# A change to a kernel

A Trainium2 kernel in raw Bass. Each change is traced through the code before it is run; then its result is given, and at the end why.

## The inputs

From the reference program:

~~~python
D_MODEL = 2048
BATCH = 1
SEQ = 256
DEPTH = 1
DEC_BATCH = 8
DEC_SEQ = 4
PAST_LEN = 2048
PAGE_SIZE = 128
N_MEM = 256
D_MIX = D_MODEL
D_A = D_MIX // 4
D_B = D_MIX // 4
D_C = D_MIX // 2
CONV_A_WIDTH = 31
S5_GROUP = 16
S5_GROUPS = D_B // S5_GROUP
S5_STATE = 64
SSD_HEAD_DIM = 64
SSD_HEADS = D_C // SSD_HEAD_DIM
SSD_GROUPS = 2
SSD_HPG = SSD_HEADS // SSD_GROUPS
SSD_STATE = 128
SSD_CONV_WIDTH = 4
SSD_CHUNK = 128
D_XBC = D_C + 2 * SSD_GROUPS * SSD_STATE
D_IN = 2 * D_A + D_B + D_C + D_XBC + SSD_HEADS
IN_SPLITS = (D_A, 2 * D_A, 2 * D_A + D_B, 2 * D_A + D_B + D_C, 2 * D_A + D_B + D_C + D_XBC)
XA_HEADS = 4
XA_HEAD_DIM = D_MODEL // XA_HEADS
D_FF = 5504
FFN_CONV_WIDTH = 3
EPS = 1e-6
kernel_name = "hymba_style_conv_s5_ssd_hybrid_step"
~~~

The reference program's inputs, by name, type and shape:

~~~text
x_prompt: float32 [1, 256, 2048]
x_sample: float32 [8, 4, 2048]
mem_prompt: float32 [1, 256, 2048]
cache_mem_k: float32 [1, 8, 256, 4, 512]
cache_mem_v: float32 [1, 8, 256, 4, 512]
state_conv_a: float32 [1, 8, 30, 512]
state_s5_re: float32 [1, 8, 32, 64]
state_s5_im: float32 [1, 8, 32, 64]
state_conv_c: float32 [1, 8, 3, 1536]
state_ssd: float32 [1, 8, 16, 64, 128]
state_ffn_conv: float32 [1, 8, 2, 5504]
norm_mix_w: float32 [1, 2048]
w_in: float32 [1, 2048, 4112]
conv_a_w: float32 [1, 31, 512]
conv_a_b: float32 [1, 512]
ln_a_w: float32 [1, 512]
ln_a_b: float32 [1, 512]
s5_lam_re: float32 [1, 32, 64]
s5_lam_im: float32 [1, 32, 64]
s5_log_dt: float32 [1, 32]
s5_b_re: float32 [1, 32, 64, 16]
s5_b_im: float32 [1, 32, 64, 16]
s5_c_re: float32 [1, 32, 16, 64]
s5_c_im: float32 [1, 32, 16, 64]
s5_d: float32 [1, 512]
s5_glu_w: float32 [1, 512, 512]
s5_glu_b: float32 [1, 512]
conv_c_w: float32 [1, 4, 1536]
conv_c_b: float32 [1, 1536]
ssd_dt_bias: float32 [1, 16]
ssd_a_log: float32 [1, 16]
ssd_d: float32 [1, 16]
ssd_norm_w: float32 [1, 1024]
w_out: float32 [1, 2048, 2048]
norm_xa_w: float32 [1, 2048]
norm_mem_w: float32 [1, 2048]
xa_wq: float32 [1, 2048, 2048]
xa_wk: float32 [1, 2048, 2048]
xa_wv: float32 [1, 2048, 2048]
xa_wo: float32 [1, 2048, 2048]
norm_ffn_w: float32 [1, 2048]
ffn_w_gate: float32 [1, 2048, 5504]
ffn_w_up: float32 [1, 2048, 5504]
ffn_conv_w: float32 [1, 3, 5504]
ffn_conv_b: float32 [1, 5504]
ffn_w_down: float32 [1, 5504, 2048]
final_norm_w: float32 [2048]
~~~

## The kernel

This version passes the check below. Parts that the changes do not touch are left out, as marked.

~~~python
import math
from contextlib import ExitStack
import concourse.bass as bass
from concourse import mybir
F32 = mybir.dt.float32
F32R = mybir.dt.float32r
ALU = mybir.AluOpType
ACT = mybir.ActivationFunctionType
AX = mybir.AxisListType
P = 128
D = 2048
KT = D // P
NP, NB, NL = 256, 8, 4
NS = NB * NL
T = NP + NS
GW = 512
GM = GW // P
SLABS = 8
D_IN = 4112
WA = 31
HA = WA - 1
UP = HA + NP
US = HA + NL
# ... lines 24 to 28 left out
NH, HP, NST = 16, 64, 128
YT = NH * HP // P
XH, XD = 4, 512
NM = 256
MT = NM // P
FF = 5504
FT = FF // P
EPS = 1e-6
# ... lines 37 to 42 left out
GROUP_DT = 8 * GW
# ... lines 44 to 50 stand in the diff
                  ("dt_rows", 1), ("u_done", 8), ("conv_a", 4), ("conv_c_taps", 12)),
    "dve_mixers": (("centred", 4), ("conf_read", 1), ("conf_scaled", 4), ("cat_a", 4), ("tok_read", 3),
# ... lines 53 to 59 stand in the diff
for series, kinds in SERIES.items():
    before = 0
    for kind, count in kinds:
# ... lines 63 to 67 left out
    def step(self, ins):
        ins.then_inc(self.sem, 1)
        self.n = self.n + 1
    def sync(self):
        self.eng.wait_ge(self.sem, self.n)
    def link(self, ins):
        self.step(ins)
        self.sync()
def hymba_step(nc, I, O):
    ctx = ExitStack()
    sems = {}
    def S(name):
        name = PLACE.get(name, (name, 0))[0]
        if name not in sems:
            sems[name] = ctx.enter_context(nc.semaphore(name))
        return sems[name]
    def at(name, count):
        return S(name), count + PLACE.get(name, (name, 0))[1]
    def alloc(stack, name, shape, dt=F32):
        return stack.enter_context(nc.sbuf_tensor(name, shape, dt))
    with ctx:
        def sb(name, shape, dt=F32):
            return alloc(ctx, name, shape, dt)
        ident = sb("ident", [P, P])
# ... lines 92 to 96 left out
        gsel = sb("gsel", [P, 2])
# ... lines 98 to 108 stand in the diff
        pairs = sb("pairs", [P, 2])
        gcol_b = sb("gcol_b", [P, 4])
        def col(base):
            return prm[:, base:base + 1]
        C_MIX, C_XA, C_MEM, C_FFN, C_FIN, C_CAB, C_LNW, C_LNB, C_S5D, C_GLB, C_SNW, C_CCB = \
            0, 16, 32, 48, 64, 80, 84, 88, 92, 96, 100, 108
        C_LR, C_LI, C_LDT, C_CCW, C_SSDD = 120, 136, 152, 168, 216
        C_CAW = 224
        lev = ExitStack()
        th = alloc(lev, "th", [P, 4, T])
        alloc(lev, "cat_hi_room", [P, 4, T])
# ... lines 120 to 125 stand in the diff
        lev = ExitStack()
        xtok = alloc(lev, "xtok", [P, 3, D])
        lev.close()
        lev = ExitStack()
# ... lines 130 to 132 left out
        lev = ExitStack()
        mtok = alloc(lev, "mtok", [P, MT, D])
# ... lines 135 to 141 left out
        mixers = ExitStack()
        lev = ExitStack()
# ... lines 144 to 150 stand in the diff
        zs = alloc(mixers, "zs", [P, YT, T])
        xc = alloc(mixers, "xc", [P, 12, T])
        wdt = alloc(mixers, "wdt", [P, KT, NH])
        dtr = alloc(mixers, "dtr", [NH, 3, T])
        tokT = alloc(mixers, "tokT", [P, 9, NH])
# ... lines 156 to 159 left out
        lev = ExitStack()
# ... lines 161 to 169 left out
        lev = ExitStack()
        va = alloc(lev, "va", [P, 4, T])
# ... lines 172 to 177 left out
        bT = alloc(lev, "bT", [P, 2, 4, P])
        cT = alloc(lev, "cT", [P, 2, 4, P])
        up = alloc(lev, "up", [P, 4, UP + NB * US])
# ... lines 181 to 187 left out
        lev = ExitStack()
        xdt = alloc(lev, "xdt", [P, 3, NH * HP])
        xds = alloc(lev, "xds", [P, NH * HP])
        btok = alloc(lev, "btok", [P, 3, 2, NST])
        cb = alloc(lev, "cb", [P, 2, 2, P])
        cbs = alloc(lev, "cbs", [NS, 2, NS])
        pvT = alloc(lev, "pvT", [P, NH * HP])
        ecl = alloc(lev, "ecl", [P, NH])
# ... lines 196 to 199 left out
        s0 = alloc(lev, "s0", [P, 2, NB, NST])
        s0T = alloc(lev, "s0T", [P, NB, P])
# ... lines 202 to 204 left out
        lev = ExitStack()
        qm = alloc(lev, "qm", [P, KT, NB, NS])
        lev.close()
        whi = sb("whi", [P, 2, 1024], F32R)
        wlo = sb("wlo", [P, 2, 1024], F32R)
        lev = ExitStack()
# ... lines 211 to 224 left out
        lev = ExitStack()
# ... lines 226 to 230 left out
        lev = ExitStack()
# ... lines 232 to 239 left out
        ahi = alloc(lev, "ahi", [P, 2, T], F32R)
        alo = alloc(lev, "alo", [P, 2, T], F32R)
        lev.close()
        lev = ExitStack()
# ... lines 244 to 246 left out
        CACHE_SLOT = [c % 4 for c in range(2 * NB - 1)] + [0]
# ... lines 248 to 260 left out
        B = [ctx.enter_context(nc.psum_tensor(f"bank{i}", [P, 512], F32)) for i in range(8)]
        def v3(ap, n):
            return ap.rearrange("p (a b) -> p a b", b=n)
        def vsplit(ap, n):
            return ap.rearrange("p (a b) -> p a b", a=n)
        def up_sample(t):
            return v3(up[:, t, UP:UP + NB * US], US)
# ... lines 268 to 271 left out
        NA = 8 * 8
        NKV = 8 * 8
        NS_B = NA + NKV
        G_OUT, G_Q, G_O, G_FF = 0, 4, 8, 12
# ... lines 276 to 278 left out
        NB_DOWN = NG_B * 8
        DG = 8
# ... lines 281 to 283 left out
        TOKENS_AT, STATES_AT, CB_AT, SSD_AT, SSD_HALF, SSD_STEP, GATE_AT = 1, 6, 9, 12, 3, 6, 60
        K_TURN_AT = (10, 17, 29, 35)
# ... lines 286 to 291 left out
        def ssd_at(y, first):
            j, r = divmod(y - first, SSD_STEP)
            return j if r == 0 and 0 <= j < YT else None
# ... lines 295 to 299 left out
        def slab_dst(slot, width):
            return raw[:, slot, 0:2 * width].rearrange("p (k n) -> p k n", k=2)
        def wait_raw(eng, fill, slot):
            eng.wait_ge(*at(f"raw_loaded{slot}", 16 * (fill + 1)))
        def wait_used_A(eng, sl):
            if sl < 0:
                return
            if sl < NA:
                g, r = divmod(sl, 8)
                eng.wait_ge(*at("in_slab" if r < 7 else "in_acc", 7 * g + r + 1 if r < 7 else 4 * (g + 1)))
            else:
                g, r = divmod(sl - NA, 8)
                eng.wait_ge(*at("kv_slab" if r < 7 else "kv_acc", 7 * g + r + 1 if r < 7 else 2 * (g + 1)))
        def wait_used_B(eng, g, r):
            if r < 0:
                g, r = g - 1, r + 8
            if isinstance(g, int) and g < 0:
                return
            if r < 7:
                eng.wait_ge(*at("b_slab", 7 * g + (r + 1)))
            elif isinstance(g, int) and g >= NG_B - 2:
                eng.wait_ge(*at("b_acc", 4 * (NG_B - 2) + FTAIL * (g - NG_B + 3)))
            else:
                eng.wait_ge(*at("b_acc", 4 * g + 4))
# ... lines 324 to 331 left out
        def _(sp):
# ... lines 333 to 353 left out
            for g, cg_ in enumerate(GORDER):
                for s in range(8):
                    sl = 8 * g + s
# ... lines 357 to 369 left out
            for g in range(8):
                w = I["xa_wk"][0] if g < 4 else I["xa_wv"][0]
                for s in range(8):
                    sl = NA + 8 * g + s
                    wait_used_A(sp, sl - 4)
                    sp.dma_start(slab_dst(sl % 4, GW), slab_src(w, s, (g % 4) * GW, GW))\
                      .then_inc(S(f"raw_loaded{sl % 4}"), 16)
            def split_group(w, g, c0, width=GW, between=None):
                for s in range(8):
                    if between:
# ... lines 380 to 385 stand in the diff
                      .then_inc(S(f"raw_loaded{s % 4}"), 16)
            def four_groups(w, g0):
                loop(sp, 4, lambda i: split_group(w, g0 + i, i * GW))
# ... lines 389 to 564 left out
        def _(pe):
            def mm(out, l, r, start=True, stop=True):
                return pe.matmul(out, lhsT=l, rhs=r, start=start, stop=stop)
# ... lines 568 to 677 left out
            def hook_in(x):
# ... lines 679 to 737 left out
                if x == CONF_AT:
                    conf_sum("conv_a", va, 6)
                if x == CONF_AT + 2:
# ... lines 741 to 761 stand in the diff
                for q3 in range(3):
                    for c in range(3):
                        w = P if c < 2 else NS
                        q = pe.transpose(B[4][0:w, (q3 * 3 + c) * NH:(q3 * 3 + c + 1) * NH],
                                         dtr[:, q3, c * P:c * P + w], ident[0:NH, 0:NH])
                q = mm(B[4][:, 256:256 + NH], ones[0:NH, :], diag[:, :])
                q.then_inc(S("tok_mm"), 1)
            def token_rows(c):
                w = P if c < 2 else NS
                pe.wait_ge(*at("conv_c", 12))
# ... lines 772 to 778 stand in the diff
                        q = pe.transpose(bk[0:w, t * P:(t + 1) * P], xc[:, 4 * hf + t, c * P:c * P + w], ident[:, :])
                    q.then_inc(S("x_t"), 1)
                bk = B[5]
                if c > 0:
                    pe.wait_ge(*at("btok", c))
# ... lines 784 to 786 left out
            def c_b():
                for c in range(2):
                    for g in range(2):
                        mm(B[6][:, (2 * c + g) * P:(2 * c + g + 1) * P], xc[:, 8 + g, c * P:(c + 1) * P],
                           xc[:, 10 + g, c * P:(c + 1) * P])
                for g in range(2):
                    q = mm(B[7][0:NS, g * NS:(g + 1) * NS], xc[:, 8 + g, NP:T], xc[:, 10 + g, NP:T])
                q.then_inc(S("cb_mm"), 1)
            def chunk_state(c):
                pe.wait_ge(*at("xds", c + 1))
                pe.wait_ge(*at("btok", 3))
                if c == 0:
                    pe.wait_ge(*at("xdt", 6))
                else:
                    pe.wait_ge(*at("st_read", 2))
                for g in range(2):
                    q = mm(B[2 + g][:, :], btok[:, c, g, :], xds[:, g * 512:(g + 1) * 512])
                q.then_inc(S("st_mm"), 1)
            def final_state():
                pe.wait_ge(*at("st_read", 4))
                for j in range(YT):
                    q = pe.transpose(B[2 + j // 4][:, (j % 4) * P:(j % 4 + 1) * P], xds[:, j * P:(j + 1) * P], ident[:, :])
                q.then_inc(S("st_mm"), 1)
# ... lines 810 to 827 stand in the diff
                        q.then_inc(S("kv_slab"), 1)
# ... lines 829 to 842 left out
            def ssd_a(j):
# ... lines 844 to 891 left out
            def gate_sums():
                for g in range(2):
                    pe.wait_ge(*at("gate_sq", g + 1))
                    if g == 0:
# ... lines 896 to 901 stand in the diff
                    token_rows(y - TOKENS_AT - 2)
                if y in (STATES_AT, STATES_AT + 1):
# ... lines 904 to 911 left out
                if j is not None:
                    if j == 0:
                        pe.wait_ge(*at("xds", 3))
                    ssd_a(j)
                j = ssd_at(y, SSD_AT + SSD_HALF)
                if j is not None:
                    ssd_b(j)
                if y == GATE_AT:
# ... lines 920 to 932 stand in the diff
                        for kk in range(2):
# ... lines 934 to 940 stand in the diff
# ... lines 941 to 1100 left out
            for half in range(2):
                base = half * FT
                def down(f, j, first, last):
                    pe.wait_ge(*at("w_lo", NB_DOWN + base + f + 1))
                    pe.wait_ge(*at("a_lo", base + f + 1))
                    slot = (NB_DOWN + base + j) % 2
# ... lines 1107 to 1113 stand in the diff
                with pe.Fori(1, FT // 4) as i:
# ... lines 1115 to 1149 left out
        def _(sc_):
# ... lines 1151 to 1178 left out
            row_load(rows[0:124, 2, :], I["conv_a_w"][0].rearrange("w (t p) -> (w t) p", p=P))
# ... lines 1180 to 1185 stand in the diff
            sc_.wait_ge(*at("s5_arg", 2))
            a(sc[:, 6, :], sc[:, 4, :], ACT.Sin, scale=0.5).then_inc(S("s5_sin"), 1)
# ... lines 1188 to 1197 left out
            def in_evac(g):
                for m in range(GM):
                    sc_.wait_ge(*at("in_acc", 4 * g + m + 1))
                    bk = B[m]
# ... lines 1202 to 1273 left out
            for r in range(5):
# ... lines 1275 to 1290 left out
                else:
                    for i, n_ in enumerate(("re", "im")):
                        sc_.dma_start(O[f"p_s5_{n_}"][0, 0].rearrange("(j a) p -> j (a p)", a=2),
                                      exa(r)[0:SJ, 0, i * P:(i + 1) * P]).then_inc(S("st_s5"), 16)
                        sc_.dma_start(O[f"s_s5_{n_}"][0].rearrange("b (j a) p -> (b j) (a p)", a=2),
                                      exa(r)[:, 1, i * P:(i + 1) * P]).then_inc(S("st_s5"), 16)
# ... lines 1297 to 1331 stand in the diff
                    sc_.wait_ge(*at("st_kv", 16 * 8))
                if g >= 4:
                    sc_.wait_ge(*at("k_t", 2 * (g - 4) + 2))
                for t in range(MT):
                    sc_.wait_ge(*at("kv_acc", 2 * g + t + 1))
                    a(vtok[:, t, (g % 4) * GW:(g % 4 + 1) * GW], B[t][:, :], ACT.Copy).then_inc(S("kv_read"), 1)
                for t in range(MT):
                    sc_.wait_ge(*at("kv_read", 2 * g + t + 1))
                    sc_.dma_start((O["p_mem_k"] if g < 4 else O["p_mem_v"])[0, 0][t * P:(t + 1) * P, g % 4, :],
                                  vtok[:, t, (g % 4) * GW:(g % 4 + 1) * GW]).then_inc(S("st_kv"), 16)
            def k_turned(g):
                for i in range(2):
# ... lines 1344 to 1350 stand in the diff
                for h in range(2):
                    sc_.wait_ge(*at("seg", 6 * j + 3 * h + 2))
# ... lines 1353 to 1358 stand in the diff
                    sc_.wait_ge(*at("s0_decayed", j))
# ... lines 1360 to 1362 left out
                for i in range(2):
# ... lines 1364 to 1366 left out
                    a(s0T[:, 4 * i:4 * i + 4, :], v3(B[6 + i][:, :], P), ACT.Copy).then_inc(S("s0_T"), 1)
            def ssd_b(j):
# ... lines 1369 to 1402 stand in the diff
            def groups_1_to_3(g0, after_slab):
# ... lines 1404 to 1418 left out
            def first_group_after_norm(n, g, w_col, x_name):
                split(g, 0)
                split(g, 1)
                for k in range(12, KT):
                    h_hi(w_col, x_name, k)
# ... lines 1424 to 1430 stand in the diff
            groups_1_to_3(G_Q, lambda s: None)
# ... lines 1432 to 1586 left out
        def _(v):
# ... lines 1588 to 1845 left out
            def s5_gated():
# ... lines 1847 to 1851 left out
                        gate_lo(m - 1)
# ... lines 1853 to 1867 stand in the diff
                if t == 1:
                    v.wait_ge(*at("mem_sq", 2))
                    ts(msum[:, 2:4], msum[:, 0:2], 1.0 / D, EPS, ALU.mult, ALU.add).then_inc(S("mem_v"), 1)
                    v.wait_ge(*at("mem_s", 1))
                    v.reciprocal(msum[:, 4:6], msum[:, 2:4]).then_inc(S("mem_v"), 1)
                if t == 2:
                    s5_gated()
            def conv_c(t):
                v.wait_ge(*at("tap_c", 2 * t + 2))
                for w in range(1, WC):
                    wc = col(C_CCW + 12 * w + t)
                    me.step(stt(xc[:, t, 0:NP], xb(t)[:, w:w + NP], wc, xc[:, t, 0:NP], ALU.mult, ALU.add))
                    vs = vsplit(xc[:, t, NP:T], NB)
                    q = stt(vs, xbr_sample(t)[:, :, w:w + NL], wc, vs, ALU.mult, ALU.add)
                    if w < WC - 1:
# ... lines 1883 to 1922 stand in the diff
                    tt(v3(xdt[0:w, c, hf * 512:(hf + 1) * 512], HP), v3(B[2 + hf][0:w, :], HP),
# ... lines 1924 to 1956 stand in the diff
                    if j > 0:
                        v.wait_ge(*at("y_mm", 2 * (j - 1) + h + 1))
                    for c in range(2):
                        stt(dec[:, h, c * P:(c + 1) * P], B[2 + h][:, c * P:(c + 1) * P],
# ... lines 1961 to 1972 stand in the diff
                    part = s0[:, j % 2, 4 * i:4 * i + 4, :]
# ... lines 1974 to 1979 stand in the diff
                tt(wlo[:, s % 2, wsl], raw[:, s % 4, wsl], whi[:, s % 2, wsl].bitcast(F32), ALU.subtract)\
                    .then_inc(S("w_lo"), 1)
# ... lines 1982 to 2015 left out
            def first_group_after_norm(n, g, w_col, name, evac, meanwhile=None):
# ... lines 2017 to 2025 left out
                v.tensor_scalar(rstd[:, :], B[4][:, 0:T], 1.0 / D, EPS, ALU.mult, ALU.add)\
                    .then_inc(S("norm_v"), 1)
# ... lines 2028 to 2055 stand in the diff
            groups_1_to_3(G_Q, q_scale, lambda s: None)
# ... lines 2057 to 2132 left out
            def gate_scale(i, m):
                f = 4 * i + m
                v.wait_ge(*at("b_acc", 4 * G_FF + 8 * i + m + 1))
                tt(gs[:, m, :], B[m][:, 0:T], rstd[:, :], ALU.mult).then_inc(S("g_read"), 1)
# ... lines 2137 to 2254 left out
~~~

## The check

Each version is built for the chip and then run in the instruction-level simulator with its race detector on. The run must end, and the outputs must be finite and agree with the reference within bounds. A version can fail by a data race, a semaphore race, a deadlock, NaN or inf, wrong values, a read of memory that it has not written, or a refusal by the build. The simulator fills memory that was never written with NaN and refuses most reads of bytes that still belong to an earlier tile.

## Change 1, to the kernel above

~~~diff
--- before.py
+++ after.py
@@ -44,7 +44,7 @@
 SERIES = {
     "act_setup": (("s5_exp", 2), ("s5_sin", 2), ("dt_act", 5), ("s5_bus", 4), ("tap_a", 8), ("s5_gelu", 4),
                   ("mem_sq", 2), ("mem_s", 1), ("memn", 2), ("tap_c", 24), ("compact", 3), ("ex_read", 10),
-                  ("memT", 16), ("conv_c", 12)),
+                  ("m_hi", 16)),
     "act_mixers": (("conf_sq", 4), ("conf_s", 1), ("conf_silu", 4), ("cat_a_hi", 4), ("gate_s", 2),
                    ("cat_c_hi", 8), ("qm", 2), ("ps_exp", 1), ("pTm_a", 2), ("osum", 1), ("os_hi", 1)),
     "dve_setup": (("s5_arg", 2), ("theta", 1), ("bc_padded", 4), ("dt_read", 1), ("dt_dve", 3),
@@ -53,7 +53,7 @@
                    ("gate_read", 2), ("gate_scaled", 8), ("cat_c", 8), ("qm_zero_v", 1), ("ps_max", 1),
                    ("ps_norm", 1), ("pTm_v", 2), ("os_lo", 1)),
     "dve_norms": (("hmix", 16), ("hxa", 16), ("hffn", 16), ("hfin", 8)),
-    "pe_mixers": (("glu_mm", 4), ("ex_mm", 5), ("conf_mm", 2), ("mem_t", 8), ("tok_mm", 1), ("ps_t", 1),
+    "pe_mixers": (("glu_mm", 4), ("ex_mm", 5), ("conf_mm", 2), ("mem_t", 8), ("ps_t", 1),
                   ("os_t", 1)),
 }
 PLACE = {}
@@ -98,11 +98,18 @@
         gneg = sb("gneg", [P, 2])
         segmask = sb("segmask", [NH, T])
         prm = sb("prm", [P, 120 + 104 + 124])
+        lev = ExitStack()
+        mlo = alloc(lev, "mlo", [P, KT, NM], F32R)
+        lev.close()
         xT = sb("xT", [P, KT, T])
+        x_spill = nc.dram_tensor("x_spill", [P, KT, T], F32, kind="Internal").ap()
         ssq = sb("ssq", [P, T])
         sqt = sb("sqt", [P, T])
         rstd = sb("rstd", [P, T])
         hbuf = sb("hbuf", [P, 2, T])
+        lev = ExitStack()
+        raw_lo = alloc(lev, "raw_lo", [P, 4, 1024], F32R)
+        lev.close()
         raw = sb("raw", [P, 4, 1024])
         msum = sb("msum", [P, 6])
         xsum = sb("xsum", [P, 2, 3])
@@ -120,6 +127,10 @@
         xbr_a = alloc(lev, "xbr_a", [P, 7, XP + NB * XS])
         alloc(lev, "cat_lo_room", [P, 24 * T - 8 * T - 7 * (XP + NB * XS)])
         xbr_b = alloc(lev, "xbr_b", [P, 5, XP + NB * XS])
+        lev.close()
+        lev = ExitStack()
+        alloc(lev, "cat_ab_room", [P, 8, T])
+        khi = alloc(lev, "khi", [P, 2, 1024], F32R)
         lev.close()
         hhi = sb("hhi", [P, KT, T], F32R)
         hlo = sb("hlo", [P, KT, T], F32R)
@@ -144,7 +155,7 @@
         hT = alloc(lev, "hT", [P, KT, T])
         lev.close()
         lev = ExitStack()
-        memT = alloc(lev, "memT", [P, KT, NM])
+        mhi = alloc(lev, "mhi", [P, KT, NM], F32R)
         lev.close()
         alloc(mixers, "hT_room", [P, KT, T])
         uT = alloc(mixers, "uT", [P, 4, T])
@@ -380,6 +391,8 @@
                         between(s)
                     if isinstance(g, int) and g == 0 and s < 4:
                         wait_used_A(sp, NS_B + s - 4)
+                    elif isinstance(g, int) and g == 0 and s < 6:
+                        wait_used_B(sp, g, s - 4)
                     else:
                         sp.wait_ge(*at("w_lo", 8 * g + (s - 3)))
                     sp.dma_start(slab_dst(s % 4, width), slab_src(w, s, c0, width))\
@@ -741,21 +754,23 @@
                     conf_sum("conf_sq", th, 7)
             for g in range(8):
                 in_group(g, hook_in)
-            for k in range(KT):
-                pair = k // 2
-                bk = B[(6, 7, 2, 3)[pair % 4]]
-                if k == 0:
+            def mem_bank(pair):
+                return B[4 + pair if pair < 4 else 6 + pair % 2]
+            def turn_mem(pair):
+                if pair == 0:
                     pe.wait_ge(*at("memn", 2))
+                    pe.wait_ge(*at("ex_read", 10))
+                elif pair == 2:
                     pe.wait_ge(*at("conf_read", 1))
-                if k == 4:
-                    pe.wait_ge(*at("in_read", 32))
-                if k % 2 == 0 and k >= 8:
-                    pe.wait_ge(*at("memT", k - 6))
-                for t in range(MT):
-                    q = pe.transpose(bk[:, (k % 2) * NM + t * P:(k % 2) * NM + (t + 1) * P],
-                                     mtok[:, t, k * P:(k + 1) * P], ident[:, :])
-                if k % 2:
-                    q.then_inc(S("mem_t"), 1)
+                elif pair >= 4:
+                    pe.wait_ge(*at("m_lo", 2 * (pair - 1)))
+                for k in (2 * pair, 2 * pair + 1):
+                    for t in range(MT):
+                        q = pe.transpose(mem_bank(pair)[:, (k % 2) * NM + t * P:(k % 2) * NM + (t + 1) * P],
+                                         mtok[:, t, k * P:(k + 1) * P], ident[:, :])
+                q.then_inc(S("mem_t"), 1)
+            for pair in range(4):
+                turn_mem(pair)
             def token_columns():
                 pe.wait_ge(*at("dt_rows", 1))
                 pe.wait_ge(*at("ex_read", 10))
@@ -772,7 +787,7 @@
                 for hf in range(2):
                     bk = B[2 + hf]
                     if c == 0:
-                        pe.wait_ge(*at("memT", KT))
+                        pe.wait_ge(*at("in_read", 32))
                     else:
                         pe.wait_ge(*at("xdt", 2 * (c - 1) + hf + 1))
                     for t in range(4):
@@ -810,18 +825,22 @@
             def kv_group(g, hook):
                 for s in range(8):
                     sl = NA + 8 * g + s
-                    wait_raw(pe, sl // 4, sl % 4)
-                    w = slab_dst(sl % 4, GW)
+                    pe.wait_ge(*at("kw_lo", 8 * g + s + 1))
+                    wh = khi[:, sl % 2, :].rearrange("p (k n) -> p k n", k=2)
+                    wl = raw_lo[:, sl % 4, :].rearrange("p (k n) -> p k n", k=2)
                     for t in range(MT):
                         if s == 0 and g > 0:
                             pe.wait_ge(*at("kv_read", 2 * (g - 1) + t + 1))
                         if s == 0 and g == 0:
                             pe.wait_ge(*at("in_read", 28 + t + 1))
                         for kk in range(2):
+                            k = 2 * s + kk
                             if g == 0 and t == 0:
-                                pe.wait_ge(*at("memT", 2 * s + kk + 1))
-                            q = mm(B[t][:, :], memT[:, 2 * s + kk, t * P:(t + 1) * P], w[:, kk, :],
-                                   s == 0 and kk == 0, s == 7 and kk == 1)
+                                pe.wait_ge(*at("m_lo", k + 1))
+                            xh, xl = mhi[:, k, t * P:(t + 1) * P], mlo[:, k, t * P:(t + 1) * P]
+                            mm(B[t][:, :], xh, wh[:, kk, :], k == 0, False)
+                            mm(B[t][:, :], xh, wl[:, kk, :], False, False)
+                            q = mm(B[t][:, :], xl, wh[:, kk, :], False, k == KT - 1)
                         if s == 7:
                             q.then_inc(S("kv_acc"), 1)
                     if s < 7:
@@ -896,6 +915,8 @@
                         pe.wait_ge(*at("seg", 48))
                     mm(B[2 + g][:, 0:T], ones[:, :], (ssq if g == 0 else sqt)[:, :]).then_inc(S("gate_mm"), 1)
             def hook_kv(y):
+                if y < 4:
+                    turn_mem(4 + y)
                 if y == TOKENS_AT:
                     token_columns()
                 if TOKENS_AT + 2 <= y < TOKENS_AT + 5:
@@ -920,13 +941,15 @@
                     gate_sums()
             for g in range(8):
                 kv_group(g, hook_kv)
-            def split_mm(out, wslot, wo, xh, xl, first, last):
-                pe.matmul(out, lhsT=whi[:, wslot, wo:wo + P], rhs=xh, start=first, stop=False)
-                pe.matmul(out, lhsT=whi[:, wslot, wo:wo + P], rhs=xl, start=False, stop=False)
-                return pe.matmul(out, lhsT=wlo[:, wslot, wo:wo + P], rhs=xh, start=False, stop=last)
+            def split_mm(out, wh, wl, wo, xh, xl, first, last):
+                pe.matmul(out, lhsT=wh[:, wo:wo + P], rhs=xh, start=first, stop=False)
+                pe.matmul(out, lhsT=wh[:, wo:wo + P], rhs=xl, start=False, stop=False)
+                return pe.matmul(out, lhsT=wl[:, wo:wo + P], rhs=xh, start=False, stop=last)
             def split_group(g, bank0, bank_free, ready, width=GW, between=None):
                 for s in range(8):
                     pe.wait_ge(*at("w_lo", 8 * g + (s + 1)))
+                    early = isinstance(g, int) and g == G_OUT and s < 2
+                    wh, wl = (khi[:, s, :], raw_lo[:, s, :]) if early else (whi[:, s % 2, :], wlo[:, s % 2, :])
                     for m in range(width // P):
                         if s == 0:
                             bank_free(m)
@@ -934,7 +957,7 @@
                             if m == 0:
                                 ready(2 * s + kk)
                             k = 2 * s + kk
-                            q = split_mm(B[bank0 + m][:, 0:T], s % 2, kk * width + m * P, hhi[:, k, :], hlo[:, k, :],
+                            q = split_mm(B[bank0 + m][:, 0:T], wh, wl, kk * width + m * P, hhi[:, k, :], hlo[:, k, :],
                                          s == 0 and kk == 0, s == 7 and kk == 1)
                         if s == 7:
                             q.then_inc(S("b_acc"), 1)
@@ -1107,7 +1130,7 @@
                     for m in range(DG):
                         if first and half == 1:
                             pe.wait_ge(*at("x_down", m + 1))
-                        q = split_mm(B[m][:, 0:T], slot, m * P, ahi[:, slot, :], alo[:, slot, :], first, last)
+                        q = split_mm(B[m][:, 0:T], whi[:, slot, :], wlo[:, slot, :], m * P, ahi[:, slot, :], alo[:, slot, :], first, last)
                     q.then_inc(S("d_slab"), 1)
                 for j in range(4):
                     down(j, j, j == 0, False)
@@ -1180,6 +1203,7 @@
             sc_.dma_start(hcol[:, 0:1], I["ssd_a_log"][0].unsqueeze(1)).then_inc(S("hcol_loaded"), 16)
             sc_.dma_start(hcol[:, 1:2], I["ssd_dt_bias"][0].unsqueeze(1)).then_inc(S("hcol_loaded"), 16)
             sc_.wait_ge(*at("s0_turned", 17))
+            sc_.dma_start(x_spill, xT[:, :, :]).then_inc(S("x_out_there"), 16)
             a(sc[:, 0, :], prm[:, C_LDT:C_LDT + SJ], ACT.Exp).then_inc(S("s5_exp"), 1)
             sc_.wait_ge(*at("s5_arg", 1))
             a(sc[:, 14, :], sc[:, 1, :], ACT.Exp).then_inc(S("s5_exp"), 1)
@@ -1297,35 +1321,54 @@
             for t in range(4):
                 sc_.wait_ge(*at("centred", t + 1))
                 a(th[:, t, :], va[:, t, :], ACT.Square).then_inc(S("conf_sq"), 1)
+            def mem_hi(k):
+                sc_.wait_ge(*at("mem_t", k // 2 + 1))
+                bk = B[4 + k // 2 if k < 8 else 6 + (k // 2) % 2]
+                a(mhi[:, k, :], bk[:, (k % 2) * NM:(k % 2 + 1) * NM], ACT.Copy, scale=col(C_MEM + k))\
+                    .then_inc(S("m_hi"), 1)
+            def k_split(y):
+                wait_raw(sc_, (NA + y) // 4, y % 4)
+                wait_used_A(sc_, NA + y - 2) if y >= 2 else sc_.wait_ge(*at("conv_c_taps", 12))
+                a(khi[:, y % 2, :], raw[:, y % 4, :], ACT.Copy).then_inc(S("kw_hi" if y < NKV else "w_hi"), 1)
+            sc_.wait_ge(*at("in_acc", 32))
+            mem_hi(0)
+            mem_hi(1)
+            k_split(0)
             in_evac(7)
-            for k in range(KT):
-                sc_.wait_ge(*at("mem_t", k // 2 + 1))
-                a(memT[:, k, :], B[(6, 7, 2, 3)[(k // 2) % 4]][:, (k % 2) * NM:(k % 2 + 1) * NM], ACT.Copy,
-                  scale=col(C_MEM + k)).then_inc(S("memT"), 1)
-            sc_.wait_ge(*at("conf_read", 1))
-            a(rstd[:, :], rstd[:, :], ACT.Sqrt).then_inc(S("conf_s"), 1)
-            for t in range(4):
-                sc_.wait_ge(*at("conf_scaled", t + 1))
-                a(va[:, t, :], va[:, t, :], ACT.Silu, bias=col(C_LNB + t)).then_inc(S("conf_silu"), 1)
-            for t in range(4):
-                sc_.wait_ge(*at("conf_silu", t + 1))
-                a(hhi[:, t, :], va[:, t, :], ACT.Copy).then_inc(S("cat_a_hi"), 1)
-            for t in range(12):
-                sc_.wait_ge(*at("conv_c_taps", t + 1))
-                a(xc[:, t, :], xc[:, t, :], ACT.Silu).then_inc(S("conv_c"), 1)
+            for k in range(2, 8):
+                mem_hi(k)
             s0_src = I["state_ssd"][0].rearrange("b (j r) p n -> j (r p) b n", r=2)
             s0_dst = O["s_ssd"][0].rearrange("b (j r) p n -> j (r p) b n", r=2)
-            sc_.wait_ge(*at("cat_a", 4))
-            sc_.wait_ge(*at("cat_b", 4))
-            sc_.wait_ge(*at("st_s5", 64))
-            sc_.wait_ge(*at("st_conv_a", 32))
-            sc_.wait_ge(*at("st_conv_c", 96))
-            for j in range(2):
-                sc_.dma_start(s0[:, j, :, :], s0_src[j]).then_inc(S(f"s0_loaded{j}"), 16)
+            def first_s0():
+                sc_.wait_ge(*at("cat_a", 4))
+                sc_.wait_ge(*at("cat_b", 4))
+                sc_.wait_ge(*at("st_s5", 64))
+                sc_.wait_ge(*at("st_conv_a", 32))
+                sc_.wait_ge(*at("st_conv_c", 96))
+                for j in range(2):
+                    sc_.dma_start(s0[:, j, :, :], s0_src[j]).then_inc(S(f"s0_loaded{j}"), 16)
+            def conf_end(y):
+                if y == 0:
+                    a(rstd[:, :], rstd[:, :], ACT.Sqrt).then_inc(S("conf_s"), 1)
+                if y == 1:
+                    for t in range(4):
+                        sc_.wait_ge(*at("conf_scaled", t + 1))
+                        a(va[:, t, :], va[:, t, :], ACT.Silu, bias=col(C_LNB + t)).then_inc(S("conf_silu"), 1)
+                    for t in range(4):
+                        sc_.wait_ge(*at("conf_silu", t + 1))
+                        a(hhi[:, t, :], va[:, t, :], ACT.Copy).then_inc(S("cat_a_hi"), 1)
+                if y in (2, 3):
+                    for t in range(6 * (y - 2), 6 * (y - 1)):
+                        a(xc[:, t, :], xc[:, t, :], ACT.Silu).then_inc(S("conv_c"), 1)
+                if y == 3:
+                    first_s0()
             def split(g, s, width=GW):
                 slot = s % 2
                 wait_raw(sc_, NS_B // 4 + 2 * g + s // 4, s % 4)
-                wait_used_B(sc_, g, s - 2)
+                if isinstance(g, int) and g == G_OUT and s < 4:
+                    sc_.wait_ge(*at("kv_acc", 16))
+                else:
+                    wait_used_B(sc_, g, s - 2)
                 a(whi[:, slot, 0:2 * width], raw[:, s % 4, 0:2 * width], ACT.Copy).then_inc(S("w_hi"), 1)
             def kv_out(g):
                 if g == 4:
@@ -1344,7 +1387,7 @@
                     sc_.wait_ge(*at("k_t", 2 * g + i + 1))
                     a(kT[:, 4 * g + 2 * i:4 * g + 2 * i + 2, :], v3(B[6 + i][:, :], NM), ACT.Copy)\
                         .then_inc(S("kT_read"), 1)
-            def ssd_a(j):
+            def ssd_decay(j):
                 if 0 < j < YT - 1:
                     sc_.wait_ge(*at(f"st_ssd{(j - 1) % 2}", 16 * ((j - 1) // 2 + 1)))
                     sc_.dma_start(s0[:, (j - 1) % 2, :, :], s0_src[j + 1]).then_inc(S(f"s0_loaded{(j - 1) % 2}"), 16)
@@ -1353,6 +1396,7 @@
                     a(dec[:, h, :], dec[:, h, :], ACT.Exp).then_inc(S("decay"), 1)
                     sc_.wait_ge(*at("seg", 6 * j + 3 * h + 3))
                     a(decs[:, h, :], decs[:, h, :], ACT.Exp).then_inc(S("decay"), 1)
+            def ssd_states(j):
                 sc_.wait_ge(*at("ebc", j + 1))
                 if j > 0:
                     sc_.wait_ge(*at("yo_read", j))
@@ -1369,34 +1413,35 @@
                 sc_.wait_ge(*at("upd_read", 2 * j + 2))
                 sc_.dma_start(s0_dst[j], s0[:, j % 2, :, :]).then_inc(S(f"st_ssd{j % 2}"), 16)
             for y in range(NKV):
+                k_split(y + 1)
+                if y < 4:
+                    mem_hi(8 + 2 * y)
+                    mem_hi(9 + 2 * y)
+                conf_end(y)
                 if y % 8 == 7:
                     kv_out(y // 8)
-                if y == STATES_AT + 2:
+                if y == STATES_AT + 3:
                     sc_.wait_ge(*at("st_out", 1))
                     sc_.dma_start(O["p_ssd"][0, 0].rearrange("(j r) p n -> (r p) j n", r=2), s0T[:, :, :])\
                        .then_inc(S("st_ssd_p"), 16)
-                if y in K_TURN_AT:
-                    k_turned(K_TURN_AT.index(y))
-                j = ssd_at(y, SSD_AT)
+                if y - 1 in K_TURN_AT:
+                    k_turned(K_TURN_AT.index(y - 1))
+                j = ssd_at(y, SSD_AT + 1)
                 if j is not None:
-                    ssd_a(j)
-                j = ssd_at(y, SSD_AT + SSD_HALF)
+                    ssd_decay(j)
+                j = ssd_at(y, SSD_AT + 2)
+                if j is not None:
+                    ssd_states(j)
+                j = ssd_at(y, SSD_AT + SSD_HALF + 2)
                 if j is not None:
                     ssd_b(j)
-                if y == GATE_AT:
+                if y == GATE_AT + 1:
                     for g in range(2):
                         sc_.wait_ge(*at("gate_read", g + 1))
                         buf = rstd[:, :] if g == 0 else hbuf[:, 0, :]
                         a(buf, buf, ACT.Sqrt).then_inc(S("gate_s"), 1)
-                if y == NKV - 1:
-                    split(G_OUT, 0)
-                    split(G_OUT, 1)
-                if y == NKV - 1:
-                    for j in range(YT):
-                        sc_.wait_ge(*at("gate_scaled", j + 1))
-                        a(hhi[:, 8 + j, :], zs[:, j, :], ACT.Copy).then_inc(S("cat_c_hi"), 1)
-                    for i in range(2):
-                        sc_.wait_ge(*at(f"st_ssd{i}", 16 * 4))
+            k_split(NKV + 1)
+            sc_.dma_start(xT[:, :, :], x_spill).then_inc(S("x_back"), 16)
             def root(n):
                 sc_.wait_ge(*at("norm_v", n + 1))
                 a(rstd[:, :], rstd[:, :], ACT.Sqrt).then_inc(S("norm_s"), 1)
@@ -1424,7 +1469,15 @@
                 for s in range(2, 8):
                     split(g, s)
                 root(n)
-            for s in range(2, 8):
+            split(G_OUT, 2)
+            split(G_OUT, 3)
+            wait_used_B(sc_, G_OUT, 1)
+            for j in range(YT):
+                sc_.wait_ge(*at("gate_scaled", j + 1))
+                a(hhi[:, 8 + j, :], zs[:, j, :], ACT.Copy).then_inc(S("cat_c_hi"), 1)
+            for i in range(2):
+                sc_.wait_ge(*at(f"st_ssd{i}", 16 * 4))
+            for s in range(4, 8):
                 split(G_OUT, s)
             groups_1_to_3(G_OUT, h_hi_early(C_XA, "x_out"))
             first_group_after_norm(1, G_Q, C_XA, "x_out")
@@ -1853,15 +1906,27 @@
                 gate_lo(3)
             for t in range(4):
                 v.wait_ge(*at("tap_a", 2 * t + 2))
+                first = up_sample(t)[:, :, 1:1 + NL]
+                windows = bass.AP(tensor=first.tensor, offset=first.offset, ap=[*first.ap, [1, HA]])
+                weights = prm[:, C_CAW + 4 + t:C_CAW + 4 * WA:4].unsqueeze(1).unsqueeze(1)\
+                    .to_broadcast([P, NB, NL, HA])
+                flat = bT[:, :, :, :].rearrange("p i a b -> p (i a b)")
+                prod = flat[:, 0:NS * HA]
+                total = flat[:, NS * HA:NS * (HA + 1)]
                 for w in range(1, WA):
                     wc = col(C_CAW + 4 * w + t)
-                    me.step(stt(va[:, t, 0:NP], up[:, t, w:w + NP], wc, va[:, t, 0:NP], ALU.mult, ALU.add))
-                    vs = vsplit(va[:, t, NP:T], NB)
-                    q = stt(vs, up_sample(t)[:, :, w:w + NL], wc, vs, ALU.mult, ALU.add)
-                    if w < WA - 1:
-                        me.link(q)
-                    else:
+                    q = stt(va[:, t, 0:NP], up[:, t, w:w + NP], wc, va[:, t, 0:NP], ALU.mult, ALU.add)
+                    if w == WA - 1:
                         q.then_inc(S("conv_a"), 1)
+                        continue
+                    me.step(q)
+                    if w == 8:
+                        me.step(tt(prod.rearrange("p (b l w) -> p b l w", b=NB, l=NL), windows, weights, ALU.mult))
+                    if w == 16:
+                        me.step(v.reduce_sum(total, prod.rearrange("p (n w) -> p n w", w=HA), axis=AX.X))
+                    if w == 24:
+                        me.step(tt(va[:, t, NP:T], va[:, t, NP:T], total, ALU.add))
+                    me.sync()
                 if t == 0:
                     s5_y(2)
                     s5_y(3)
@@ -1883,40 +1948,56 @@
                         me.link(q)
                     else:
                         q.then_inc(S("conv_c_taps"), 1)
-            for t in range(8):
+            for t in range(12):
                 conv_c(t)
             v.wait_ge(*at("conf_mm", 1))
             for t in range(4):
                 stt(va[:, t, :], B[6][:, 0:T], -1.0 / 512, va[:, t, :], ALU.mult, ALU.add).then_inc(S("centred"), 1)
-            for t in range(8, 10):
-                conv_c(t)
             v.wait_ge(*at("centred", 4))
             v.wait_ge(*at("conf_mm", 2))
             ts(rstd[:, :], B[7][:, 0:T], 1.0 / 512, EPS, ALU.mult, ALU.add).then_inc(S("conf_read"), 1)
-            v.wait_ge(*at("conf_s", 1))
-            me.link(v.reciprocal(rstd[:, :], rstd[:, :]))
-            for t in range(4):
-                stt(va[:, t, :], va[:, t, :], col(C_LNW + t), rstd[:, :], ALU.mult, ALU.mult)\
-                    .then_inc(S("conf_scaled"), 1)
-            for t in range(10, 12):
-                conv_c(t)
-            for t in range(4):
-                v.wait_ge(*at("cat_a_hi", t + 1))
-                tt(hlo[:, t, :], va[:, t, :], hhi[:, t, :].bitcast(F32), ALU.subtract).then_inc(S("cat_a"), 1)
-            v.wait_ge(*at("cat_a", 4))
-            v.wait_ge(*at("st_s5", 64))
-            v.wait_ge(*at("st_conv_a", 32))
-            v.wait_ge(*at("st_conv_c", 96))
-            v.wait_ge(*at("tok_mm", 1))
-            src = B[4][:, 0:9 * NH].rearrange("p (q c h) -> p q c h", q=3, c=3)
-            dst = tokT[:, :, :].rearrange("p (q c) h -> p q c h", q=3)
-            v.tensor_copy(dst[:, :, 0:2, :], src[:, :, 0:2, :]).then_inc(S("tok_read"), 1)
-            v.tensor_copy(dst[0:NS, :, 2, :], src[0:NS, :, 2, :]).then_inc(S("tok_read"), 1)
-            v.tensor_copy(ecl[:, :], B[4][:, 256:256 + NH]).then_inc(S("tok_read"), 1)
-            v.wait_ge(*at("tok_read", 3))
+            def mem_lo(k):
+                v.wait_ge(*at("m_hi", k - k % 2 + 2))
+                bk = B[4 + k // 2 if k < 8 else 6 + (k // 2) % 2]
+                stt(mlo[:, k, :], bk[:, (k % 2) * NM:(k % 2 + 1) * NM], col(C_MEM + k), mhi[:, k, :].bitcast(F32),
+                    ALU.mult, ALU.subtract).then_inc(S("m_lo"), 1)
+            def k_split(y):
+                v.wait_ge(*at("kw_hi", y + 1) if y < NKV else at("w_hi", y - NKV + 1))
+                tt(raw_lo[:, y % 4, :], raw[:, y % 4, :], khi[:, y % 2, :].bitcast(F32), ALU.subtract)\
+                    .then_inc(S("kw_lo" if y < NKV else "w_lo"), 1)
+            v.wait_ge(*at("x_out_there", 16))
+            mem_lo(0)
+            mem_lo(1)
+            k_split(0)
+            for k in range(2, 8):
+                mem_lo(k)
             def per_head(q, c, w, h0=0, n=NH):
                 return tokT[0:w, 3 * q + c, h0:h0 + n].unsqueeze(2).to_broadcast([w, n, HP])
-            for c in range(3):
+            def conf_end(y):
+                if y == 1:
+                    v.wait_ge(*at("conf_s", 1))
+                    me.link(v.reciprocal(rstd[:, :], rstd[:, :]))
+                    for t in range(4):
+                        stt(va[:, t, :], va[:, t, :], col(C_LNW + t), rstd[:, :], ALU.mult, ALU.mult)\
+                            .then_inc(S("conf_scaled"), 1)
+                if y == 2:
+                    for t in range(4):
+                        v.wait_ge(*at("cat_a_hi", t + 1))
+                        tt(hlo[:, t, :], va[:, t, :], hhi[:, t, :].bitcast(F32), ALU.subtract)\
+                            .then_inc(S("cat_a"), 1)
+                    v.wait_ge(*at("cat_a", 4))
+            def token_columns():
+                v.wait_ge(*at("st_s5", 64))
+                v.wait_ge(*at("st_conv_a", 32))
+                v.wait_ge(*at("st_conv_c", 96))
+                v.wait_ge(*at("tok_mm", 1))
+                src = B[4][:, 0:9 * NH].rearrange("p (q c h) -> p q c h", q=3, c=3)
+                dst = tokT[:, :, :].rearrange("p (q c) h -> p q c h", q=3)
+                v.tensor_copy(dst[:, :, 0:2, :], src[:, :, 0:2, :]).then_inc(S("tok_read"), 1)
+                v.tensor_copy(dst[0:NS, :, 2, :], src[0:NS, :, 2, :]).then_inc(S("tok_read"), 1)
+                v.tensor_copy(ecl[:, :], B[4][:, 256:256 + NH]).then_inc(S("tok_read"), 1)
+                v.wait_ge(*at("tok_read", 3))
+            def token_rows(c):
                 w = P if c < 2 else NS
                 for hf in range(2):
                     v.wait_ge(*at("x_t", 2 * c + hf + 1))
@@ -1924,33 +2005,39 @@
                        per_head(0, c, w, 8 * hf, 8), ALU.mult).then_inc(S("xdt"), 1)
                 v.wait_ge(*at("b_t", c + 1))
                 v.tensor_copy(btok[0:w, c, :, :], v3(B[5][0:w, 0:2 * P], P)).then_inc(S("btok"), 1)
-            v.wait_ge(*at("xdt", 6))
-            tt(v3(xds[:, :], HP), v3(xdt[:, 0, :], HP), per_head(2, 0, P), ALU.mult).then_inc(S("xds"), 1)
-            v.wait_ge(*at("st_mm", 1))
-            for g in range(2):
-                v.tensor_copy(pvT[:, g * 512:(g + 1) * 512], B[2 + g][:, :]).then_inc(S("st_read"), 1)
-            tt(v3(xds[:, :], HP), v3(xdt[:, 1, :], HP), per_head(2, 1, P), ALU.mult).then_inc(S("xds"), 1)
-            v.wait_ge(*at("st_mm", 2))
-            v.wait_ge(*at("st_read", 2))
-            me.link(tt(v3(xds[:, :], HP), v3(pvT[:, :], HP), ecl[:, :].unsqueeze(2).to_broadcast([P, NH, HP]),
-                       ALU.mult))
-            for g in range(2):
-                part = xds[:, g * 512:(g + 1) * 512]
-                tt(part, B[2 + g][:, :], part, ALU.add).then_inc(S("st_read"), 1)
-            v.wait_ge(*at("st_mm", 3))
-            me.step(v.tensor_copy(s0T[:, 0:4, :], v3(B[2][:, :], P)))
-            v.tensor_copy(s0T[:, 4:8, :], v3(B[3][:, :], P)).then_inc(S("st_out"), 1)
-            v.wait_ge(*at("cb_mm", 1))
-            v.tensor_copy(cb[:, :, :, :], B[6][:, :].rearrange("p (c g n) -> p c g n", c=2, g=2))\
-                .then_inc(S("cb_read"), 1)
-            v.tensor_copy(cbs[:, :, :], v3(B[7][0:NS, 0:2 * NS], NS)).then_inc(S("cb_read"), 1)
-            v.wait_ge(*at("btok", 3))
+                if c == 2:
+                    v.wait_ge(*at("xdt", 6))
+                    tt(v3(xds[:, :], HP), v3(xdt[:, 0, :], HP), per_head(2, 0, P), ALU.mult).then_inc(S("xds"), 1)
+            def chunk_state(c):
+                v.wait_ge(*at("st_mm", c + 1))
+                if c == 0:
+                    for g in range(2):
+                        v.tensor_copy(pvT[:, g * 512:(g + 1) * 512], B[2 + g][:, :]).then_inc(S("st_read"), 1)
+                    tt(v3(xds[:, :], HP), v3(xdt[:, 1, :], HP), per_head(2, 1, P), ALU.mult).then_inc(S("xds"), 1)
+                else:
+                    v.wait_ge(*at("st_read", 2))
+                    me.link(tt(v3(xds[:, :], HP), v3(pvT[:, :], HP), ecl[:, :].unsqueeze(2).to_broadcast([P, NH, HP]),
+                               ALU.mult))
+                    for g in range(2):
+                        part = xds[:, g * 512:(g + 1) * 512]
+                        tt(part, B[2 + g][:, :], part, ALU.add).then_inc(S("st_read"), 1)
+            def final_state():
+                v.wait_ge(*at("st_mm", 3))
+                me.step(v.tensor_copy(s0T[:, 0:4, :], v3(B[2][:, :], P)))
+                v.tensor_copy(s0T[:, 4:8, :], v3(B[3][:, :], P)).then_inc(S("st_out"), 1)
             def masked_b(g):
                 tt(bm[:, :, :], btok[0:NS, 2, g, :].unsqueeze(1).to_broadcast([NS, NB, NST]),
                    bmask[0:NS, :].unsqueeze(2).to_broadcast([NS, NB, NST]), ALU.mult).then_inc(S("masked_b"), 1)
-            masked_b(0)
-            tt(v3(xds[0:NS, :], HP), v3(xdt[0:NS, 2, :], HP), per_head(2, 2, NS), ALU.mult).then_inc(S("xds"), 1)
-            for j in range(YT):
+            def c_b():
+                v.wait_ge(*at("cb_mm", 1))
+                v.tensor_copy(cb[:, :, :, :], B[6][:, :].rearrange("p (c g n) -> p c g n", c=2, g=2))\
+                    .then_inc(S("cb_read"), 1)
+                v.tensor_copy(cbs[:, :, :], v3(B[7][0:NS, 0:2 * NS], NS)).then_inc(S("cb_read"), 1)
+            def sample_tokens():
+                v.wait_ge(*at("btok", 3))
+                masked_b(0)
+                tt(v3(xds[0:NS, :], HP), v3(xdt[0:NS, 2, :], HP), per_head(2, 2, NS), ALU.mult).then_inc(S("xds"), 1)
+            def ssd_a(j):
                 for h in range(2):
                     hd = 2 * j + h
                     v.wait_ge(*at("abc", hd + 1))
@@ -1961,12 +2048,14 @@
                             tokT[:, 3 + c, hd:hd + 1], negmask[:, :], ALU.subtract, ALU.add).then_inc(S("seg"), 1)
                     stt(decs[:, h, :], B[2 + h][0:NS, NP:T], tokT[0:NS, 5, hd:hd + 1], negs[:, :],
                         ALU.subtract, ALU.add).then_inc(S("seg"), 1)
+            def ssd_b(j):
                 v.wait_ge(*at("yo_mm", j + 1))
                 tt(yo[:, :], B[4][:, 256:256 + P + NS], eb[:, :], ALU.mult).then_inc(S("yo_read"), 1)
                 me.link(stt(hbuf[:, 0, :], xc[:, j, :], col(C_SSDD + j), B[5][:, 0:T], ALU.mult, ALU.add))
                 v.wait_ge(*at("yo_read", j + 1))
                 me.link(tt(hbuf[:, 0, P:T], hbuf[:, 0, P:T], yo[:, :], ALU.add))
                 tt(zs[:, j, :], zs[:, j, :], hbuf[:, 0, :], ALU.mult).then_inc(S("gated"), 1)
+            def ssd_update(j):
                 v.wait_ge(*at("upd_mm", j + 1))
                 v.wait_ge(*at("s0_decayed", j + 1))
                 for i in range(2):
@@ -1974,6 +2063,55 @@
                     tt(part, v3(B[6 + i][:, :], NST), part, ALU.add).then_inc(S("upd_read"), 1)
                 if j == 3:
                     masked_b(1)
+            def gate_root(g):
+                v.wait_ge(*at("gate_s", g + 1))
+                buf = rstd[:, :] if g == 0 else hbuf[:, 0, :]
+                me.link(v.reciprocal(buf, buf))
+            def gate_scale(j):
+                stt(zs[:, j, :], zs[:, j, :], col(C_SNW + j), rstd[:, :] if j < 4 else hbuf[:, 0, :],
+                    ALU.mult, ALU.mult).then_inc(S("gate_scaled"), 1)
+            for y in range(NKV):
+                k_split(y + 1)
+                if y < 4:
+                    mem_lo(8 + 2 * y)
+                    mem_lo(9 + 2 * y)
+                conf_end(y)
+                if y == TOKENS_AT + 1:
+                    token_columns()
+                if TOKENS_AT + 2 <= y < TOKENS_AT + 5:
+                    token_rows(y - TOKENS_AT - 2)
+                if y in (STATES_AT, STATES_AT + 1):
+                    chunk_state(y - STATES_AT)
+                if y == STATES_AT + 2:
+                    final_state()
+                if y == CB_AT:
+                    c_b()
+                if y == CB_AT + 1:
+                    sample_tokens()
+                j = ssd_at(y, SSD_AT)
+                if j is not None:
+                    ssd_a(j)
+                j = ssd_at(y, SSD_AT + SSD_HALF)
+                if j is not None:
+                    ssd_b(j)
+                j = ssd_at(y, SSD_AT + SSD_HALF + 1)
+                if j is not None:
+                    ssd_update(j)
+                if y == GATE_AT:
+                    for g in range(2):
+                        v.wait_ge(*at("gate_mm", g + 1))
+                        if g == 0:
+                            v.wait_ge(*at("gated", YT))
+                        ts(rstd[:, :] if g == 0 else hbuf[:, 0, :], B[2 + g][:, 0:T], 1.0 / 512, EPS,
+                           ALU.mult, ALU.add).then_inc(S("gate_read"), 1)
+                if y in (GATE_AT + 1, GATE_AT + 2):
+                    gate_root(y - GATE_AT - 1)
+                if y == NKV - 1:
+                    for j in range(4):
+                        gate_scale(j)
+            k_split(NKV + 1)
+            for j in range(4, YT):
+                gate_scale(j)
             def split(g, s, width=GW):
                 v.wait_ge(*at("w_hi", 8 * g + (s + 1)))
                 wsl = slice(0, 2 * width)
@@ -2028,28 +2166,15 @@
                 split(g, 7)
                 v.wait_ge(*at("norm_s", n + 1))
                 me.link(v.reciprocal(rstd[:, :], rstd[:, :]))
-            for g in range(2):
-                v.wait_ge(*at("gate_mm", g + 1))
-                if g == 0:
-                    v.wait_ge(*at("gated", YT))
-                ts(rstd[:, :] if g == 0 else hbuf[:, 0, :], B[2 + g][:, 0:T], 1.0 / 512, EPS, ALU.mult, ALU.add)\
-                    .then_inc(S("gate_read"), 1)
-            for g in range(2):
-                v.wait_ge(*at("gate_s", g + 1))
-                buf = rstd[:, :] if g == 0 else hbuf[:, 0, :]
-                me.link(v.reciprocal(buf, buf))
-            for j in range(YT):
-                stt(zs[:, j, :], zs[:, j, :], col(C_SNW + j), rstd[:, :] if j < 4 else hbuf[:, 0, :],
-                    ALU.mult, ALU.mult).then_inc(S("gate_scaled"), 1)
-            split(G_OUT, 0)
-            split(G_OUT, 1)
+            split(G_OUT, 2)
+            split(G_OUT, 3)
             for j in range(YT):
                 v.wait_ge(*at("cat_c_hi", j + 1))
                 q = tt(hlo[:, 8 + j, :], zs[:, j, :], hhi[:, 8 + j, :].bitcast(F32), ALU.subtract)
                 q.then_inc(S("cat_c"), 1)
-            v.wait_ge(*at("cat_c", 8))
-            for s in range(2, 8):
+            for s in range(4, 8):
                 split(G_OUT, s)
+            v.wait_ge(*at("x_back", 16))
             add_out = lambda i, m: x_add(G_OUT, "x_out", i, m)
             groups_1_to_3(G_OUT, add_out, h_lo_early(1, C_XA, "hxa"))
             first_group_after_norm(1, G_Q, C_XA, "hxa", add_out)
~~~

### Trace

1. Hunks in order.
- SERIES: `memT` and `conv_c` leave `act_setup`, `m_hi` (16) joins; `tok_mm` leaves `pe_mixers`.
- Allocation: `mlo` over `xT`, DRAM `x_spill`, `raw_lo` (F32R) over `raw`, `khi` inside the `hhi` region, `mhi` replaces `memT`.
- SP: for g = 0, s = 4, 5 the wait becomes `wait_used_B`.
- PE: `turn_mem` on banks 4 to 7; three-matmul `kv_group`; `split_mm` takes operands; G_OUT slabs 0, 1 use `khi`/`raw_lo`.
- ACT: spill of `xT`, `mem_hi`, `k_split`, `conf_end`, shifted SSD hooks, reload of `xT`.
- DVE: windowed sample convolution through `bT`; `mem_lo`, `k_split`; SSD work moved into a `y` loop.

2. Aliases. `mlo` is 16×256×4 = 16384 B over `xT` of 16×288×4 = 18432 B, so it fits. `raw_lo` equals `raw` in size. `khi` starts 8×288×4 = 9216 B into `hhi` and ends at 17408 B, inside `hhi[:, 8:16]`; the `conf_end` writes to `hhi[:, 0:4]` miss it. It overlaps `xbr_a`, which follows `th` and `cat_hi_room` at the same 9216 B. The first `khi` write waits on `conv_c_taps` 12, which covers the DVE readers. The `st_conv_c` store, and readers of the `xbr` buffers on other engines, are in left-out lines.

3. Series counts. ACT issues `mem_hi` 0 to 7 before the loop and 8 to 15 at y = 0 to 3, 16 in all, as the last kind of `act_setup`. In `act_mixers`, `conf_sq`, `conf_s` (y=0), `conf_silu` and `cat_a_hi` (y=1), `gate_s` (y=61), `cat_c_hi` keep their order. In `dve_mixers`, `conf_scaled` (y=1), `cat_a` then `tok_read` (y=2, since TOKENS_AT+1 = 2), `gate_read` (60), `gate_scaled` (63 and after) match the list. In `pe_mixers`, `mem_t` pairs 4 to 7 come at y = 0 to 3 with `tok_mm` now separate. The offsets agree.

4. Does `mlo` overwrite `xT` before the spill? DVE runs `v.wait_ge(*at("x_out_there", 16))` before `mem_lo(0)`. Other readers of `xT` in the in-projection phase are left out.

5. The reload `sc_.dma_start(xT[:, :, :], x_spill)` overwrites `mlo`, last read by PE at slab y = 63. It follows `k_split(65)`, which calls `wait_used_A(sc_, 127)`: r = 7, `kv_acc` ≥ 16. The spill completion reaches ACT through `x_out_there`, `m_lo`, PE, `kv_acc`. DVE waits `x_back` 16 before `add_out`. That chain is closed.

6. Bank turns. Pair 0 (B4) waits `ex_read` 10, pair 2 (B6) waits `conf_read`, which DVE raises after `centred` 4 and its B7 read. Pair 4 reuses B6 and waits `m_lo` 6, covering k = 4, 5; pair 5 (B7) waits `m_lo` 8; pair 6 waits 10; pair 7 waits 12. `mem_lo(k)` waits `m_hi` k−k%2+2, so ACT has left the bank before DVE reads. `token_columns` writes B4 at y = 1 after PE's wait on `m_lo` 4 in slab 1; B5 is written at y = 3, after `m_lo` 4. Both are covered.

7. `conf_end(0)` on ACT lost `sc_.wait_ge(*at("conf_read", 1))`. `mem_hi(4)` earlier waits `mem_t` 3, which PE raises only after waiting `conf_read`; the order holds transitively. The Silu on `xc` lost its `conv_c_taps` wait, but `k_split(0)` and `k_split(1)` wait for 12.

8. Deadlock at the start? ACT: `in_acc` 32, `mem_hi(0)` needs `mem_t` 1, which needs `memn` and `ex_read`, both earlier on ACT. `k_split(0)` needs `conv_c_taps` 12, which DVE issues before `centred`. PE pair 2 needs `conf_read`, needing `conf_mm` 2 from the in loop. No cycle arises here.

9. Deadlock in the loop? ACT iteration y starts with `k_split(y+1)`, waiting for PE slab y−1; PE slab y needs DVE `k_split(y)`, issued at the top of DVE iteration y−1.
- PE hook 1 needs `m_lo` 8 and `dt_rows`: available. ACT iteration 0 `mem_hi(8)` needs PE hook 0; DVE `mem_lo(8)` follows.
- DVE iteration 1 waits `conf_s` (ACT 0); ACT iteration 1 waits `conf_scaled` (DVE 1, after `mem_lo(11)` needing ACT 1's earlier `mem_hi(11)`).
- PE hook 3: `turn_mem(7)`, then `token_rows(0)` waits `conv_c` 12, from ACT iteration 3, after `k_split(4)` (slab 2 done) and `mem_hi(14)` needing `mem_t` 8, raised just before. DVE iteration 3 begins with `k_split(4)` needing `kw_hi` 5, which ACT has issued. This resolves.
- `first_s0` waits `cat_a` 4 from DVE iteration 2.
- SSD: DVE `ssd_a` at 12, ACT decay at 13, states at 14, PE `ssd_b` at 15. ACT iteration 14 needs slab 14, which needs DVE `k_split(14)`, top of DVE 13. `ssd_states` waits on PE output in left-out lines. Last j = 7: ACT `ssd_b` at 17+42 = 59, inside 64.
- PE `ssd_a(0)` at 12 waits `xds` 3, from DVE y = 10.
No printed wait forms a cycle.

10. `xds` in `sample_tokens` (y = 10) overwrites what PE `final_state` read; DVE waited `st_mm` 3 at y = 8. The `s0T` store moves to ACT y = 9, before the SSD writes at 14; the wait on `st_ssd_p` is left out.

11. Slots. `khi[y%2]` waits slab y−2 used. SP refills `raw` slot after `wait_used_A(sl−4)`, the PE read of `raw_lo`, itself after DVE's read. G_OUT slabs: NS_B = 128, `k_split(64)` waits fill 32 of slot 0, matching `split`. SP s = 4, 5 waits `b_slab` 1, 2, PE's use of `raw_lo[0]`, `raw_lo[1]`. `split(G_OUT, 2)` writes `whi[0]` after `kv_acc` 16; s = 4 waits `b_slab` 3.

12. `cat_c_hi` writes `hhi[:, 8:16]` over `khi`; `wait_used_B(sc_, G_OUT, 1)` is `b_slab` 2, PE's last `khi` read. Slabs 0, 1 need only k = 0 to 3, so no cycle. DVE `hlo[:, 8+j]` follows `cat_c_hi`.

13. In-place low part: `tt(raw_lo, raw, khi.bitcast(F32))` writes the bytes it reads, element for element, after `kw_hi`. The DMA writes under `raw`, PE reads under `raw_lo`, written first by DVE. The next DMA writes `raw` anew before any `raw` read. `xT` is rewritten whole by the reload. Whether the build accepts F32R aliasing DMA-written bytes, the Trainium skill does not say.

14. Windowed convolution. `windows` is [P, 8, 4, 30], highest offset 1+3+29 = 33 < US = 34. `weights` takes columns 228+t step 4 below 348, 30 taps. `bT` holds 1024 floats; `prod` plus `total` need 992. Each stage is followed by `me.sync()`. `bT` is written at t = 0 before `s5_y(2)` and `s5_y(3)`; the readers of `bT` and their order against this write are in left-out lines. The last sample add (w = 24) is synced before the `conv_a` increment.

15. Removed `v.wait_ge(*at("cat_c", 8))`: the following `split` writes `wlo`, not `hlo` or `zs`; possible aliases of `wlo` with mixer buffers are ordered on ACT by the `st_ssd` waits only from s = 4. `whi` and `wlo` are allocated after the mixer levels, and `split(G_OUT, 2)` now precedes those `st_ssd` waits; the earlier version also split two slabs before them, and ACT waits on `st_ssd` for j up to 5 inside the loop. Overlap with `s0` cannot be formed from printed lines.

16. Weighing. No printed line yields a certain fault. The open risks are races in unprinted lines (`khi` against the other readers of `xbr`, `bT` scratch), then build rules on aliases. The riskiest new access is `cat_c_hi` over `khi`, closed by `wait_used_B(sc_, G_OUT, 1)`. The forecast is a pass.

Verdict before the run: it passes the check (chance of passing: 57 in 100).

### Result

The version passed the check. It also gave the right result on a Trainium2 chip.

## Why change 1 passed

A near version failed with a data race:

~~~text
PsumBankConflict: PSUM bank conflict (core 0): Activation READ(bank6) and the earlier PE WRITE(bank6) both use PSUM bank 6, partitions 0-31, and nothing orders them: the earlier instruction is PE instruction #883 and engine Activation is only synchronized with PE instructions through #867.
Prior Instruction I-2623 :  PE Matmult out=[dt.float32@bank6_set+384:[[512, 128], [1, 128]]] in=[dt.float32@ident_set:[[128, 128], [1, 128]], dt.float32@mtok_set+3712:[[4096, 128], [1, 128]]] start_tensor_calc=True stop_tensor_calc=True is_transpose=True tile_size=(128, 128) tile_position=(0, 0)  update:S[pe_mixers]++1
[cut]
~~~

From that version to this one:

~~~diff
--- before.py
+++ after.py
@@ -45,5 +45,5 @@
     "act_setup": (("s5_exp", 2), ("s5_sin", 2), ("dt_act", 5), ("s5_bus", 4), ("tap_a", 8), ("s5_gelu", 4),
                   ("mem_sq", 2), ("mem_s", 1), ("memn", 2), ("tap_c", 24), ("compact", 3), ("ex_read", 10),
-                  ("m_hi", 16), ("conv_c", 12)),
+                  ("m_hi", 16)),
     "act_mixers": (("conf_sq", 4), ("conf_s", 1), ("conf_silu", 4), ("cat_a_hi", 4), ("gate_s", 2),
                    ("cat_c_hi", 8), ("qm", 2), ("ps_exp", 1), ("pTm_a", 2), ("osum", 1), ("os_hi", 1)),
@@ -54,5 +54,5 @@
                    ("ps_norm", 1), ("pTm_v", 2), ("os_lo", 1)),
     "dve_norms": (("hmix", 16), ("hxa", 16), ("hffn", 16), ("hfin", 8)),
-    "pe_mixers": (("glu_mm", 4), ("ex_mm", 5), ("conf_mm", 2), ("mem_t", 8), ("tok_mm", 1), ("ps_t", 1),
+    "pe_mixers": (("glu_mm", 4), ("ex_mm", 5), ("conf_mm", 2), ("mem_t", 8), ("ps_t", 1),
                   ("os_t", 1)),
 }
@@ -764,5 +764,5 @@
                     pe.wait_ge(*at("conf_read", 1))
                 elif pair >= 4:
-                    pe.wait_ge(*at("m_lo", 2 * (pair - 1) if pair >= 6 else 2 * (pair - 2) + 2))
+                    pe.wait_ge(*at("m_lo", 2 * (pair - 1)))
                 for k in (2 * pair, 2 * pair + 1):
                     for t in range(MT):
~~~

The fragile place is the shared semaphores. `at` adds the counts of all earlier kinds in a series, so a wait is right only if the engine increments in the listed order; this rule comes from the code.

The change defers `turn_mem(4)` to `turn_mem(7)` into `hook_kv`, where `token_columns` raises `tok_mm` at y = 1, after six `mem_t` increments. The passing version takes `tok_mm` out of `pe_mixers`, so `mem_t` counts alone.

In the near version `("tok_mm", 1)` stayed. `mem_t` has offset 4 + 5 + 2 = 11, and the `tok_mm` increment is the 18th on `pe_mixers`. `mem_hi(12)` waits for 11 + 7 = 18 and so can pass before pair 6 is transposed into `mem_bank(6)`, which is `B[6]`. The message fits: an Activation read of bank6 unordered against I-2623, a transpose from `mtok` at offset 3712 = 2048 + 13 × 128 (t = 1, k = 13), the last of pair 6. The reader's own line is cut from the message. Activation is synchronized through #867, 16 PE instructions before #883, which matches the 12 matmuls of one slab and the 4 transposes of pair 6 that follow the `tok_mm` matmul; `mem_hi(12)` is the first Activation read of `B[6]` under that wait. The Trainium skill, PSUM — Partial Sum Buffer, states that such an overlap raises an error and corrupts reads.

Removing `conv_c` from `act_setup` avoids the same fault: its six increments at y = 2 come before the last two of `m_hi` at y = 3 (not run separately). The changed `m_lo` wait alters nothing, since 2 × (pair − 2) + 2 equals 2 × (pair − 1).

The trace in hindsight. Step 3 decided it, noting that `mem_t` pairs 4 to 7 run at y = 0 to 3 with `tok_mm` separate; step 16 ranked another access as riskiest.

Step 9 is false in "ACT iteration 14 needs slab 14, which needs DVE `k_split(14)`, top of DVE 13": that iteration starts with `k_split(15)`, which calls `wait_used_A(sc_, NA + 13)`, so it needs slab 13, which needs DVE `k_split(13)` at the top of DVE iteration 12. The slip does not change the finding that no cycle forms. 

Steps 2, 4, 9, 10, 14 and 15 rested on left-out lines (`st_conv_c`, `xT` readers, the waits of `ssd_states`, `st_ssd_p`, `bT`, `wlo` aliases). The simulator pass found no race there, the build accepted the F32R aliases of step 13, and the chip run gave the right result.

To carry over. When work is moved into hooks or loops in a kernel where several named counts share one semaphore by offsets, list each engine's increments in the new program order and check that no kind is raised in the middle of another kind's run.
